# A change to a kernel

A Trainium2 kernel in raw Bass. Each change is traced through the code before it is run; then its result is given, and at the end why.

## The inputs

From the reference program:

~~~python
D_MODEL = 2048
BATCH = 1
SEQ = 128
DEPTH = 1
DEC_BATCH = 1
DEC_SEQ = 512
PAST_LEN = 256
GRID_W = 64
Q_BLOCK = 128
ROPE_THETA = 10000.0
EPS = 1e-6
H_A = 8
DK_A = 64
DV_A = 2 * DK_A
H_B = 8
KV_B = 2
DH_B = 128
G_B = H_B // KV_B
A_Q = H_A * 2 * DK_A
A_K = H_A * 2 * DK_A
A_V = H_A * DV_A
A_G = H_A * DV_A
B_Q = H_B * DH_B
B_K = KV_B * DH_B
B_V = KV_B * DH_B
B_G = H_B * DH_B
D_IN = A_Q + A_K + A_V + A_G + B_Q + B_K + B_V + B_G
D_MIX = A_V + B_Q
SPLIT_POINTS = [int(s) for s in np.cumsum([A_Q, A_K, A_V, A_G, B_Q, B_K, B_V])]
kernel_name = "hymba_diff_gqa_diffusion_step"
_drawn_inputs = setup_inputs
def setup_inputs(seed: int = 0) -> dict:
    key = jax.random.key(seed)
    ks = jax.random.split(key, 24)
    f = jnp.float32
    nrm = lambda k, s: jax.random.normal(k, s, f)
    d = D_MODEL
    return {
        "x_prompt": nrm(ks[0], (BATCH, SEQ, d)),
        "x_sample": nrm(ks[1], (DEC_BATCH, DEC_SEQ, d)),
        "cache_diff_k": nrm(ks[2], (DEC_BATCH, DEPTH, PAST_LEN, H_A, 2 * DK_A)),
        "cache_diff_v": nrm(ks[3], (DEC_BATCH, DEPTH, PAST_LEN, H_A, DV_A)),
        "cache_gqa_k": nrm(ks[4], (DEC_BATCH, DEPTH, PAST_LEN, KV_B, DH_B)),
        "cache_gqa_v": nrm(ks[5], (DEC_BATCH, DEPTH, PAST_LEN, KV_B, DH_B)),
        "c": nrm(ks[6], (DEC_BATCH, d)),
        "c_ctx": nrm(ks[7], (d,)),
        "w_ada": nrm(ks[8], (DEPTH, d, 3 * d)) * (0.5 * d ** -0.5),
        "b_ada": nrm(ks[9], (DEPTH, 3 * d)) * 0.02,
        "g_norm": 1.0 + 0.05 * nrm(ks[10], (DEPTH, d)),
        "w_in": nrm(ks[11], (DEPTH, d, D_IN)) * d ** -0.5,
        "lam_q1": nrm(ks[12], (DEPTH, H_A, DK_A)) * 0.1,
        "lam_k1": nrm(ks[13], (DEPTH, H_A, DK_A)) * 0.1,
        "lam_q2": nrm(ks[14], (DEPTH, H_A, DK_A)) * 0.1,
        "lam_k2": nrm(ks[15], (DEPTH, H_A, DK_A)) * 0.1,
        "subln_g": 1.0 + 0.05 * nrm(ks[16], (DEPTH, DV_A)),
        "q_norm_g": 1.0 + 0.05 * nrm(ks[17], (DEPTH, DH_B)),
        "k_norm_g": 1.0 + 0.05 * nrm(ks[18], (DEPTH, DH_B)),
        "w_out": nrm(ks[19], (DEPTH, D_MIX, d)) * D_MIX ** -0.5,
        "g_final": 1.0 + 0.05 * nrm(ks[20], (d,)),
    }
def setup_inputs(seed=0):
    import zlib
    import numpy as np
    out = dict(_drawn_inputs(seed))
    spreads = {}
    factors = {'cache_diff_k': 2.778,
     'cache_gqa_k': 8.0,
     'cache_gqa_v': 8.0,
     'lam_q1': 6.767,
     'lam_k1': 6.133,
     'lam_q2': 8.0,
     'lam_k2': 8.0,
     'subln_g': 8.0,
     'q_norm_g': 8.0}
    for name, (base, spread) in spreads.items():
        noise = np.random.default_rng([zlib.crc32(name.encode()), seed]).standard_normal(out[name].shape)
        drawn = base * np.exp(spread * noise) if base else spread * noise
        out[name] = __import__('jax').numpy.asarray(drawn.astype(out[name].dtype))
    for name, factor in factors.items():
        out[name] = (out[name] * factor).astype(out[name].dtype)
    return out
~~~

## The kernel

This version passes the check below. Parts that the changes do not touch are left out, as marked.

~~~python
import math
from contextlib import ExitStack
import numpy as np
import concourse.bass as bass
from concourse import mybir
F32 = mybir.dt.float32
F32R = mybir.dt.float32r
ALU = mybir.AluOpType
ACT = mybir.ActivationFunctionType
AX_X = mybir.AxisListType.X
P = 128
D_MODEL = 2048
KT = D_MODEL // P
TILES = 5
LAT = 4
PAST = 2
NKEY = (LAT + PAST) * P
H_A, DK_A = 8, 64
H_B, KV_B, DH = 8, 2, 128
NCOL = 512
LAM_INIT = 0.8 - 0.6 * math.exp(0.0)
EPS = 1e-6
GRID_W = 64
# ... lines 24 to 27 left out
KV_IT = 0
# ... lines 29 to 31 left out
OUTS = D_MODEL // NCOL
Y_LEFT = D_MODEL // 2
ITS = OUT_IT + OUTS
RING = 3
W_RING = 4
W_AHEAD = 3
RAW_RING = 2
# ... lines 39 to 41 left out
ADA_TILES = [2, 4, 4, 4, 2]
BLOCKS = len(ADA_TILES)
ADA_FIRST = [sum(ADA_TILES[:c]) for c in range(BLOCKS)]
ADA_LOADS = [2 * n for n in ADA_TILES]
ADA_LOAD0 = [sum(ADA_LOADS[:c]) for c in range(BLOCKS)]
HT_GROUPS = 4
KV_QK_STEP = 13
SPLIT_K = 6
SEGMENTS = [(KV_IT, 0, 2), (G_IT, 0, 2), (KV_IT, 2, SPLIT_K), (G_IT, 2, SPLIT_K), (KV_IT, SPLIT_K, KT), (G_IT, SPLIT_K, KT)]
SEGMENTS += [(it, 0, KT) for it in range(G_IT + 1, ITS)]
PARTS = 4
COPIED, ADDED, LAST_ADDED = (0, 1), (2, 3), (4, 5)
# ... lines 54 to 63 stand in the diff
    return TILES * (it + PARTS) + t + 1
MIX = list(range(H_A, H_A + H_B)) + list(range(H_A))
# ... lines 66 to 123 left out
        for piece, place in zip(flat, LAST_PLACES[s]):
# ... lines 125 to 129 left out
        elif piece[0] in ("V", "GT"):
# ... lines 131 to 142 left out
for _k in range(KT):
# ... lines 144 to 149 left out
for _cc in range(1, OUTS):
    _it = OUT_IT + _cc
    for _i, (_p, _s) in enumerate(GATE_PLACES[_cc]):
        GATE_SUMS[(OUT_IT + _p, _s)] = (_cc, [2 * _i, 2 * _i + 1])
    for _q, (_p, _s) in enumerate(GATE_LOAD_AT[_cc]):
# ... lines 155 to 172 stand in the diff
def count_turns():
    first, place, used = {}, [], [0] * (RING + TILES)
    def take(key, banks):
        first[key] = len(place)
        for b in banks:
            place.append((b, used[b]))
            used[b] += 1
    take("VEC", [2])
    def block(c):
        take(("ADA", c), [c % 2])
        take(("COLS", c), [c % 2])
    for i in range(TILES * HT_GROUPS):
        take(("HT", i), [RING + i % TILES])
    for c in range(BLOCKS):
        block(c)
    b = 0
    for it in range(ITS):
        for s in range(KT):
            if (it, s) in GATE_SUM_AT:
                take(("GATE", GATE_SUM_AT[(it, s)]), [0])
            for step in steps_at(it, s):
# ... lines 194 to 196 left out
                if step[:2] == ("QK", KV_IT):
                    take(step, [1, 2, 1, 2])
                    continue
                take(step, [(b + i) % RING for i in range(n)])
                b = (b + n) % RING
    return first, place
TURN, PLACE = count_turns()
def build(nc, x_prompt, x_sample, cache_diff_k, cache_diff_v, cache_gqa_k, cache_gqa_v, c, c_ctx, w_ada,
          b_ada, g_norm, w_in, lam_q1, lam_k1, lam_q2, lam_k2, subln_g, q_norm_g, k_norm_g, w_out, g_final,
          ropes_a, ropes_b, y_prompt, y_sample, new_dk, new_dv, new_gk, new_gv):
    w_in2 = w_in[0]
    w_out2 = w_out[0]
# ... lines 209 to 227 left out
    def place(name, shape, dt, start):
        size = 4 * int(np.prod(shape[1:]))
        return nc.alloc_sbuf_tensor_at(name, list(shape), dt, offset=start), start + size
    def new(name, shape, dt=F32):
# ... lines 232 to 238 stand in the diff
    w_hi = new("w_hi", [P, W_RING, NCOL], F32R)
    w_lo = new("w_lo", [P, W_RING, NCOL], F32R)
    w_raw = new("w_raw", [P, RAW_RING, 2, NCOL])
    r1 = region(4 * 12800)
    ada_raw, e = place("ada_raw", [P, ADA_RING, 2 * D_MODEL // 2], F32, r1)
    vec_rows, e = place("vec_rows", [96, P], F32, e)
# ... lines 245 to 251 left out
        for name, tiles, shape in attn:
# ... lines 253 to 259 left out
    pt_f, _ = place("pt_f", [P, NKEY], F32, pt0)
    v_f, _ = place("v_f", [P, 7, DH], F32, pt0 - 4 * 7 * 2 * DH)
# ... lines 262 to 264 left out
    r2 = region(4 * TILES * D_MODEL)
    x_sb, e = place("x_sb", [P, TILES, D_MODEL], F32, r2)
    zs, e = place("zs", [P, TILES, NCOL], F32, r2)
    x_add, _ = place("x_add", [P, TILES, NCOL], F32, r2)
    kv_raw, e = place("kv_raw", [P, 2, 2, 2 * DH], F32, e)
# ... lines 270 to 277 stand in the diff
    sq_o, e = place("sq_o", [P, 2, DH], F32, e)
    gate_acc0, e1 = place("gate_acc0", [P, 2, NCOL], F32, e)
    gate_raw0, e1 = place("gate_raw0", [P, NCOL], F32, e1)
    og, e = place("og", [P, TILES, 2 * DH], F32, e)
    assert max(e0, e1, e) <= r2 + 4 * TILES * D_MODEL
    y_junk, e0 = place("y_junk", [P, NCOL], F32, s0)
    gate_raw1, e0 = place("gate_raw1", [P, 2, 4, NCOL], F32, e0)
    gate_acc1, e0 = place("gate_acc1", [P, 2, NCOL], F32, e0)
    assert e0 <= e
    rs0 = region(4 * 2 * TILES * P)
    row_st, _ = place("row_st", [P, 2, TILES * P], F32, rs0)
    gate_b, _ = place("gate_b", [P, 2, NCOL], F32, rs0)
    rope_a = new("rope_a", [P, 2, LAT, DK_A // 2])
    rope_b = new("rope_b", [P, 2, LAT, DH // 2])
    ident = new("ident", [P, P])
    gate_sel = new("gate_sel", [P, 2, 2])
    norms = new("norms", [P, 3, DH])
    ada_rows = new("ada_rows", [P, 512])
    vec = new("vec", [P, 96])
    cs = new("cs", [P, 32])
    mod_a = new("mod_a", [P, KT, 2])
    mod_b = new("mod_b", [P, KT, 2])
# ... lines 300 to 305 left out
    with ExitStack() as ctx:
# ... lines 307 to 309 left out
        def sem(name):
            return ctx.enter_context(nc.semaphore(name))
        x_in = [sem(f"x_in{t}") for t in range(TILES)]
        vec_in, lam_in, rope_in, norm_in = sem("vec_in"), sem("lam_in"), sem("rope_in"), sem("norm_in")
        ada_in = [sem(f"ada_in{b}") for b in range(ADA_RING)]
        raw_in = [sem(f"raw_in{b}") for b in range(RAW_RING)]
# ... lines 316 to 321 stand in the diff
        w_hi_done, w_lo_done = sem("w_hi_done"), sem("w_lo_done")
        tile_done, z_full, z_free = sem("tile_done"), sem("z_full"), sem("z_free")
        bank_full = [sem(f"bank_full{b}") for b in range(RING + TILES)]
        bank_free = [sem(f"bank_free{b}") for b in range(RING + TILES)]
        act_chain, dve_chain, pool_chain = sem("act_chain"), sem("dve_chain"), sem("pool_chain")
        kv_in = sem("kv_in")
        qk_ready = sem("qk_ready")
        qk_hi_done = sem("qk_hi_done")
        v_hi_done, v_lo_done = sem("v_hi_done"), sem("v_lo_done")
        sq_ready, zr_ready, zn_ready = sem("sq_ready"), sem("zr_ready"), sem("zn_ready")
        g_exp, g_one, g_inv, g_ready = sem("g_exp"), sem("g_one"), sem("g_inv"), sem("g_ready")
        tail_done, max_ready, exp_done, p_ready = sem("tail_done"), sem("max_ready"), sem("exp_done"), sem("p_ready")
        pt_hi_done = sem("pt_hi_done")
        o_part, o_sq, o_rstd, og_ready = sem("o_part"), sem("o_sq"), sem("o_rstd"), sem("og_ready")
        gr_ready = sem("gr_ready")
        row_out, row_in = ([sem(f"row_{w}{b}") for b in range(2)] for w in ("out", "in"))
        o_hi_done, o_lo_done = sem("o_hi_done"), sem("o_lo_done")
# ... lines 339 to 346 left out
        def wait_full(eng, n):
            b, i = PLACE[n]
            eng.wait_ge(bank_full[b], i + 1)
        def wait_free(eng, n):
            b, i = PLACE[n]
            eng.wait_ge(bank_free[b], i + 1)
        def RB(n):
            return banks[PLACE[n][0]]
        def free_sem(n):
            return bank_free[PLACE[n][0]]
# ... lines 357 to 422 left out
        def zs_free(eng, it):
# ... lines 424 to 426 left out
            eng.wait_ge(state_out, STATE_DONE[it - 1])
            wait_free(eng, TURN[("QK", it - 1, 0)] + banks_of("QK", it - 1, 0) - 1)
        def wait_outputs(eng, a, t):
            if group_kind(a) == "G":
                wait_free(eng, TURN[("GT", a, t)])
            elif group_kind(a) == "D":
                eng.wait_ge(og_ready, before(OG_DONE, a) + t + 1)
# ... lines 434 to 437 left out
        def ada_slot(m):
            c_, _ = ada_place(m)
            ks = 8 // ADA_TILES[c_]
            return ada_raw[:, m % ADA_RING, :].rearrange("p (k u n) -> p k u n", k=ks, u=2), ks
        def load_w(eng, j):
            it, s = ORDER[2 * j]
            if j >= RAW_RING:
                eng.wait_ge(w_lo_done, 2 * (j - RAW_RING) + 2)
            dst = w_raw[:, j % RAW_RING]
            landed = (raw_first if j < EARLY_PAIRS else raw_in)[j % RAW_RING]
            if D_IT <= it < OUT_IT:
                for u in range(2):
                    eng.dma_start(dst[:, u, :].rearrange("p (s c) -> p s c", s=4),
                                  wa_v[it - D_IT, :, s + u]).then_inc(landed, 16)
                return
            if it == KV_IT:
                for u in range(2):
                    eng.dma_start(dst[:, u, :], w_v[:, s + u, KB0:KB0 + NCOL]).then_inc(landed, 16)
            elif it < D_IT:
                for u, c0 in enumerate((QB0, GB0)):
                    c0 += 2 * DH * (it - G_IT)
                    eng.dma_start(dst[:, :, 2 * DH * u:2 * DH * (u + 1)],
                                  w_v[:, s:s + 2, c0:c0 + 2 * DH]).then_inc(landed, 16)
            else:
                c0 = NCOL * (it - OUT_IT)
# ... lines 463 to 480 stand in the diff
                    c_, e = ada_place(m)
                    if e == ADA_LOADS[c_] - 1:
                        wait_full(sp, TURN[("ADA", c_)])
                    else:
                        sp.wait_ge(ada_used, m - c_ + 1)
                c_, e = ada_place(n)
                dst, ks = ada_slot(n)
                w = P * ADA_TILES[c_]
                for u in range(2):
# ... lines 490 to 499 stand in the diff
            for t in range(TILES):
                dst = y_prompt[0] if t == 0 else y_sample[0, P * (t - 1):P * t, :]
                sp.wait_ge(y_left, t + 1)
                sp.dma_start(dst[:, 0:Y_LEFT], y_sb[:, t, 0:Y_LEFT]).then_inc(y_out, 16)
                if t < TILES - 1:
                    sp.wait_ge(y_right, t + 1)
                    sp.dma_start(dst[:, Y_LEFT:], y_sb[:, t, Y_LEFT:]).then_inc(y_out, 16)
            sp.wait_ge(y_out, 32 * TILES)
        @block.tensor
        def _(pe):
            def claim(n):
                b, i = PLACE[n]
                if i:
                    pe.wait_ge(bank_free[b], i)
                return banks[b]
            def filled(ins, n):
                ins.then_inc(bank_full[PLACE[n][0]], 1)
# ... lines 517 to 526 left out
            def modulation(c_, e):
                m = ADA_LOAD0[c_] + e
                n = TURN[("ADA", c_)]
                bank = claim(n) if e == 0 else RB(n)
                pe.wait_ge(ada_in[m % ADA_RING], 32 * (m // ADA_RING + 1))
                src, ks = ada_slot(m)
                w = P * ADA_TILES[c_] // 2
                for k in range(ks):
                    for j in range(4):
                        ins = pe.matmul(bank[32 * j:32 * j + 2, 0:w], csv[:, ks * e + k, :],
                                        src[:, k, 1 - j // 2, w * (j % 2):w * (j % 2 + 1)],
                                        start=(e == 0 and k == 0), stop=(e == ADA_LOADS[c_] - 1 and k == ks - 1))
                if e < ADA_LOADS[c_] - 1:
                    ins.then_inc(ada_used, 1)
                else:
                    filled(ins, n)
# ... lines 543 to 561 stand in the diff
                        modulation(c_, e)
                    else:
                        columns(c_)
            def project_tile(q, t):
                (_, k0, k1), s, b = SEGMENTS[SEG_OF[q]], ORDER[q][1], q % W_RING
                tok = slice(P * t, P * (t + 1))
                return split_matmul(z_ps[:, t, :], xt_hi[:, s, tok], xt_lo[:, s, tok], w_hi[:, b, :],
                                    w_lo[:, b, :], start=(s == k0), stop=(s == k1 - 1))
            def project(q, after):
# ... lines 571 to 587 stand in the diff
                    elif t == TILES - 1:
                        ins.then_inc(tile_done, 1)
                    after(t)
            def transpose(bank, col, src):
                return pe.transpose(bank[:, col:col + P], src, ident[:, :])
            def step_qk(a, part):
# ... lines 594 to 599 left out
                bank = claim(n)
# ... lines 601 to 616 left out
            def s_pair(n, t, tails):
                q0 = P * (t - 1) if t else LAT * P
                rows = [slice(DK_A * c_, DK_A * (c_ + 1)) for c_ in range(2)]
# ... lines 620 to 662 left out
            def step_t(a, t, part):
# ... lines 664 to 666 left out
                bank = claim(turn)
# ... lines 668 to 671 left out
            def step_v(a, t):
# ... lines 673 to 676 left out
                bank = claim(n)
                tiles = [(0, 0)] if t == 0 else [(j, j + 1) for j in range(LAT + PAST)]
# ... lines 679 to 693 left out
            def step_gt(a, t):
                n = TURN[("GT", a, t)]
                pe.wait_ge(gr_ready, n_step(a, t) + 1)
                bank = claim(n)
# ... lines 698 to 700 left out
            def step_o(a, part):
# ... lines 702 to 704 left out
                bank = claim(n)
# ... lines 706 to 708 left out
            def step_gate(cc):
                n = TURN[("GATE", cc)]
                bank = claim(n)
# ... lines 712 to 714 left out
                for r in range(2):
                    for j in range(4):
# ... lines 717 to 728 stand in the diff
                    for kind, a, tile, part in pieces[t]:
                        if kind == "QK":
                            step_qk(a, part)
                        elif kind == "S":
# ... lines 733 to 744 left out
            for t in range(TILES):
                for q in range(len(ORDER) - W_RING, len(ORDER)):
                    if t == 0:
                        pe.wait_ge(w_lo_done, q + 1)
                    ins = project_tile(q, t)
                ins.then_inc(z_full, 1)
        @block.scalar
        def _(act):
# ... lines 753 to 781 stand in the diff
                    act.wait_ge(raw_first[j % RAW_RING], 32 * (j // RAW_RING + 1))
                else:
                    act.wait_ge(raw_in[j % RAW_RING], 32 * ((j - EARLY_PAIRS) // RAW_RING + 1))
                if kg >= W_RING:
# ... lines 786 to 792 stand in the diff
                copy(zs[:, t, :], z_ps[:, t, :]).then_inc(z_free, 1)
            def v_hi(a):
# ... lines 795 to 797 left out
                act.wait_ge(z_free, z_turn(a, TILES - 1))
                if g == "D":
                    copy(v_f[:, 0:TILES, :], zs[:, :, 2 * DH:3 * DH]).then_inc(v_lo_done, 1)
                    act.wait_ge(kv_in, KV_LOADED[a])
                    copy(v_f[:, TILES:, :], kv_raw[:, 1, :, 0:DH]).then_inc(v_lo_done, 1)
                    return
                for c_ in range(N_VH[a]):
                    v0 = (2 * DH if g == "D" else 2 * DH + DH * c_)
                    copy(v_hl[c_][:, 0:TILES, 0:DH], zs[:, :, v0:v0 + DH]).then_inc(v_hi_done, 1)
                act.wait_ge(kv_in, KV_LOADED[a])
                for c_ in range(N_VH[a]):
                    copy(v_hl[c_][:, TILES:, 0:DH], kv_raw[:, 1, :, DH * c_:DH * (c_ + 1)]).then_inc(v_hi_done, 1)
# ... lines 810 to 820 left out
            def scores_out(a, t):
# ... lines 822 to 824 left out
                if group_kind(a) == "D":
                    for c_ in range(2):
                        wait_full(act, n + c_)
                        kn = 512 if t else P
                        copy(s_sb[:, t % 2, c_, 0:kn], RB(n + c_)[:, 0:kn],
                             scale=DK_A ** -0.5).then_inc(free_sem(n + c_), 1)
                    if t:
                        wait_full(act, n + 2)
                        copy(s_sb[:, t % 2, :, 512:NKEY], RB(n + 2)[:, :].rearrange("p (c k) -> p c k", c=2),
                             scale=DK_A ** -0.5).then_inc(free_sem(n + 2), 1)
                    return
                for c_ in range(2):
                    for k0, kn in [(0, P)] if t == 0 else [(0, 512), (512, 256)]:
                        wait_full(act, n)
                        copy(s_sb[:, t % 2, c_, k0:k0 + kn], RB(n)[:, 0:kn],
                             scale=stat[:, 1, 2 * t + c_:2 * t + c_ + 1]).then_inc(free_sem(n), 1)
# ... lines 841 to 857 left out
            def o_low(a, t):
# ... lines 859 to 866 left out
                if group_kind(a) == "D":
                    copy(o_sum[:, t % 2, 0:DH], RB(n)[:, 0:DH]).then_inc(free_sem(n), 1)
# ... lines 869 to 879 left out
            def rows_out(a):
                n = TURN[("O", a, 0)]
                for c_ in range(heads(a)):
                    r = before(ROW_DONE, a) + c_
                    if r < N_SPILL:
# ... lines 885 to 891 stand in the diff
                        copy(row_st[:, c_, 0:P], RB(n + 1)[:, 0:P]).then_inc(free_sem(n + 1), 1)
                    else:
                        wait_tile(act, KT * OUT_IT - 1)
                        wait_full(act, n)
                        copy(xt_hi[:, r, P:], RB(n)[:, 0:LAT * P]).then_inc(o_hi_done, 1)
                        wait_full(act, n + 1)
                        copy(xt_hi[:, r, 0:P], RB(n + 1)[:, 0:P]).then_inc(o_hi_done, 1)
                    n += 2
            def row_hi(r):
                act.wait_ge(row_in[r % 2], 16 * (r // 2 + 1))
                wait_tile(act, KT * (OUT_IT - 1) + r)
                copy(xt_hi[:, r, :], row_st[:, r % 2, :]).then_inc(o_hi_done, 1)
# ... lines 904 to 910 left out
            def final_scale(t):
                cols = y_sb[:, t, 0:Y_LEFT]
                act.wait_ge(y_rstd, t + 1)
# ... lines 914 to 926 stand in the diff
                if seg_start(q) and SEG_OF[q] - 1 in COPIED:
                    z_part(SEG_OF[q] - 1, TILES - 1)
                if s == 0 and G_IT + 1 < it <= OUT_IT:
# ... lines 930 to 935 stand in the diff
                    act.wait_ge(lam_ready, 1)
# ... lines 937 to 985 left out
            act.dma_start(y_sample[0, P * (LAT - 1):P * LAT, Y_LEFT:], y_sb[:, TILES - 1, Y_LEFT:]).then_inc(y_out, 16)
        @block.vector
        def _(dve):
# ... lines 989 to 992 left out
            dve.tensor_copy(vec[:, :], RB(n)[:, 0:96]).then_inc(free_sem(n), 1)
# ... lines 994 to 997 left out
            dve.tensor_tensor(cs[:, :], vec[:, 0:32], cs_t[:, :], ALU.mult).then_inc(cs_ready, 1)
# ... lines 999 to 1005 stand in the diff
            def modulation_columns(c_):
                n = TURN[("COLS", c_)]
                wait_full(dve, n)
                kts = ADA_TILES[c_]
                k0, halves = ADA_FIRST[c_], kts // 2
                cols = RB(n)[:, 0:P * halves].rearrange("p (h j q) -> p h j q", h=halves, j=4)
                def tiles_of(mod, h):
                    return mod[:, k0:k0 + kts, :].rearrange("p (j h) r -> p h j r", j=2)[:, h]
                def vec_of(first, h):
                    of_h = vec[:, first + k0:first + k0 + kts].rearrange("p (j h) -> p h j", j=2)[:, h]
                    return of_h.unsqueeze(2).broadcast_to([P, 2, 2])
                for h in range(halves):
                    ins = dve.scalar_tensor_tensor(tiles_of(mod_a, h), cols[:, h, 0:2, 0:2], 1.0, vec_of(48 + KT, h),
                                                   ALU.add, ALU.add)
                link(ins)
                for h in range(halves):
                    ins = dve.tensor_tensor(tiles_of(mod_b, h), cols[:, h, 2:4, 0:2], vec_of(48, h), ALU.add)
                ins.then_inc(free_sem(n), 1)
# ... lines 1024 to 1035 stand in the diff
                    link(dve.tensor_tensor(lam_raw[i][:, 0, :], lam_raw[i][:, 0, :], lam_raw[i][:, 1, :], ALU.mult))
                for i in range(2):
# ... lines 1038 to 1044 left out
                link(dve.tensor_tensor(lam[:, 0, :], lam[:, 3, :], lam[:, 2, :], ALU.subtract))
                link(dve.tensor_scalar(lam[:, 1, :], lam[:, 0, :], -LAM_INIT, None, ALU.add))
# ... lines 1047 to 1058 stand in the diff
                dve.tensor_tensor(w_lo[:, b, :], w_raw[:, kg // 2 % RAW_RING, kg % 2, :], w_hi[:, b, :].bitcast(F32),
                                  ALU.subtract).then_inc(w_lo_done, 1)
            def z_add(g, t):
# ... lines 1062 to 1065 left out
                dve.wait_ge(z_full, TILES * g + t + 1)
                dve.tensor_tensor(zs[:, t, :] if g in LAST_ADDED else part, z_ps[:, t, :], part, ALU.add
                                  ).then_inc(z_free, 1)
            def norm_sums(a):
                dve.wait_ge(z_free, z_turn(a, TILES - 1))
# ... lines 1071 to 1077 left out
            def rotate(a):
# ... lines 1079 to 1088 left out
                    dve.wait_ge(zn_ready, a + 1)
                ng, half_d, tab = (4, DK_A // 2, rope_a) if g == "D" else (2, DH // 2, rope_b)
# ... lines 1091 to 1097 stand in the diff
                dve.tensor_tensor(tmp[2], x1, sin, ALU.mult)
                link(dve.tensor_tensor(tmp[3], x2, cos, ALU.mult))
                link(dve.tensor_tensor(x1, tmp[0], tmp[1], ALU.subtract))
                dve.tensor_tensor(x2, tmp[2], tmp[3], ALU.add).then_inc(qk_ready, 1)
            def v_lo(a):
# ... lines 1103 to 1106 left out
                for c_ in range(N_VH[a]):
                    v0 = (2 * DH if g == "D" else 2 * DH + DH * c_)
                    dve.wait_ge(v_hi_done, done + c_ + 1)
                    dve.tensor_tensor(v_hl[c_][:, 0:TILES, DH:], zs[:, :, v0:v0 + DH],
                                      v_hl[c_][:, 0:TILES, 0:DH].bitcast(F32), ALU.subtract).then_inc(v_lo_done, 1)
# ... lines 1112 to 1212 left out
            def gate_rows_out(cc):
# ... lines 1214 to 1217 left out
                for j in range(4):
                    rows = slice(32 * j, 32 * j + 2)
# ... lines 1220 to 1243 left out
            def gate_sums(cc, ks):
                for k in ks:
# ... lines 1246 to 1257 left out
                    for r in range(2):
                        weight = cs[:, KT * r + k:KT * r + k + 1]
                        if k == 0:
                            ins = dve.tensor_scalar(acc[:, r, :], src, weight, None, ALU.mult)
# ... lines 1262 to 1276 stand in the diff
                    z_add(SEG_OF[q] - 1, TILES - 1)
                if it > OUT_IT and s == 0:
# ... lines 1279 to 1363 left out
        def _(pool):
            link = linker(pool, pool_chain)
            link(pool.memset(half[:, :], -0.5))
            pool.memset(ident[:, :], 0.0).then_inc(id_set, 1)
# ... lines 1368 to 1371 left out
                link(pool.tensor_scalar(out, in_, 1.0 / mean_of, EPS, ALU.mult, ALU.add))
                return pool.tensor_tensor(out, out, half[:, 0:n], ALU.pow)
# ... lines 1374 to 1383 stand in the diff
                        pool.dma_start(norms[:, i, :], v_.broadcast_to([P, DH])).then_inc(norm_in, 16)
                    pool.dma_start(rope_a[:, :, :, :], ropes_a).then_inc(rope_in, 16)
                    pool.dma_start(rope_b[:, :, :, :], ropes_b).then_inc(rope_in, 16)
            def load_lambda():
                wait_full(pool, TURN[("ADA", BLOCKS - 1)])
# ... lines 1389 to 1498 left out
            for it, s in ORDER:
# ... lines 1500 to 1524 left out
                if (it, c_step) == (G_IT, 4):
                    pool.wait_ge(qk_ready, G_IT)
                    bias = b_ada[:, 2 * D_MODEL:].rearrange("a (c j n) -> a c j n", c=OUTS, j=4)
# ... lines 1528 to 1584 left out
def rope_table(rot_dim):
# ... lines 1586 to 1589 left out
    rows = (token // GRID_W).astype(np.float32)[:, None] * inv_freq
# ... lines 1591 to 1610 left out
~~~

## The check

Each version is built for the chip and then run in the instruction-level simulator with its race detector on. The run must end, and the outputs must be finite and agree with the reference within bounds. A version can fail by a data race, a semaphore race, a deadlock, NaN or inf, wrong values, a read of memory that it has not written, or a refusal by the build. The simulator fills memory that was never written with NaN and refuses most reads of bytes that still belong to an earlier tile.

## Change 1, to the kernel above

~~~diff
--- before.py
+++ after.py
@@ -54,10 +54,16 @@
 ORDER = [(it, s) for it, k0, k1 in SEGMENTS for s in range(k0, k1)]
 SEG_OF = [g for g, (it, k0, k1) in enumerate(SEGMENTS) for s in range(k0, k1)]
 EARLY_PAIRS = (SPLIT_K + KT) // 2
+OPEN = 4
+FIRST_TILES, LATER_TILES = (0, 1, 2), (3, 4)
+OPEN_UNITS = [(q, t) for tiles in (FIRST_TILES, LATER_TILES) for q in range(OPEN) for t in tiles]
+OPEN_Z = [(SEG_OF[q], t) for q, t in OPEN_UNITS if q % 2]
 def seg_start(q):
     return q == 0 or SEG_OF[q] != SEG_OF[q - 1]
 def seg_end(q):
     return q == len(ORDER) - 1 or SEG_OF[q] != SEG_OF[q + 1]
+def z_count(g, t):
+    return OPEN_Z.index((g, t)) + 1 if g < 2 else TILES * g + t + 1
 def chore_step(it, s):
     return s - SPLIT_K if it == G_IT else s
 def z_turn(it, t):
@@ -155,18 +161,18 @@
         GATE_LOADS.setdefault((OUT_IT + _p, _s), []).append((_cc, _q))
     GATE_SUM_AT[(_it, GATE_OUT[_cc])] = GATE_ROWS_AT[(_it, GATE_OUT[_cc])] = GATE_OUT_AT[(_it, GATE_OUT[_cc] + 1)] = _cc
 def ada_slots(c):
-    n = ADA_LOADS[c]
-    if c == 1:
-        return [(3 * e + 1) // 2 for e in range(n)]
-    return [16 + 7 * (ADA_LOAD0[c] - ADA_LOAD0[2] + e) // 2 for e in range(n)]
+    return [TILES * OPEN + 13 * (ADA_LOAD0[c] - ADA_LOAD0[2] + e) // 4 for e in range(ADA_LOADS[c])]
+OPEN_ADA = {5: [0], 8: [1], 11: [2], 13: [5], 15: [6], 16: [7]}
+OPEN_HT_ADA = {1: 3, 3: 4}
+OPEN_COLS = 18
 ADA_PIECES, MOD_AT = {}, {}
-for _c in range(1, BLOCKS):
+for _c in range(2, BLOCKS):
     for _e, _i in enumerate(ada_slots(_c)):
         ADA_PIECES.setdefault(_i, []).append(("ADA", _c, _e))
     ADA_PIECES.setdefault(ada_slots(_c)[-1] + 2, []).append(("COLS", _c, 0))
     MOD_AT[ada_slots(_c)[-1] // TILES] = _c
-H_AT, _q = {}, 0
-for _k in range(1, KT):
+H_AT, _q = {}, OPEN - 1
+for _k in range(2, KT):
     H_AT[_q] = _k
     _c = max(c for c in range(BLOCKS) if ADA_FIRST[c] <= min(_k + 1, KT - 1))
     _q = max([_q + 1] + [q for q, c in MOD_AT.items() if c == _c])
@@ -232,7 +238,7 @@
         return place(name, shape, dt, region(4 * int(np.prod(shape[1:]))))[0]
     x0 = region(4 * KT * TILES * P)
     xt_hi, _ = place("xt_hi", [P, KT, TILES * P], F32R, x0)
-    x_junk, _ = place("x_junk", [P, D_MODEL], F32, x0)
+    x_junk, _ = place("x_junk", [P, D_MODEL], F32, x0 + 4 * (KT * TILES * P - D_MODEL))
     x0 = region(4 * KT * TILES * P)
     xt_lo, _ = place("xt_lo", [P, KT, TILES * P], F32R, x0)
     xn_t, _ = place("xn_t", [P, KT, TILES * P], F32, x0)
@@ -270,8 +276,9 @@
     s0 = e
     s_sb, e = place("s_sb", [P, 2, 2, NKEY], F32, e)
     rope_t, _ = place("rope_t", [P, 4, LAT * NCOL // 4], F32, s0)
-    sq_k, _ = place("sq_k", [P, TILES, 2 * DH], F32, s0)
-    part_g, e0 = place("part_g", [P, TILES, NCOL], F32, e)
+    part_g, _ = place("part_g", [P, TILES, NCOL], F32, s0)
+    rope_k, e0 = place("rope_k", [P, 4, LAT * NCOL // 4], F32, e)
+    sq_k, e0 = place("sq_k", [P, TILES, 2 * DH], F32, e0)
     sg, e = place("sg", [P, TILES, 2 * DH], F32, e)
     sq_q, _ = place("sq_q", [P, TILES, 2 * DH], F32, pt0)
     o_sum, e = place("o_sum", [P, 2, 2 * DH], F32, e)
@@ -316,6 +323,7 @@
         raw_first = [sem(f"raw_first{b}") for b in range(RAW_RING)]
         ada_used = sem("ada_used")
         id_set = sem("id_set")
+        mod_rows = sem("mod_rows")
         cs_step, cs_ready, mod_ready = sem("cs_step"), sem("cs_ready"), sem("mod_ready")
         x_sq, x_rstd, x_hat = sem("x_sq"), sem("x_rstd"), sem("x_hat")
         h_mod, h_hi, h_lo = sem("h_mod"), sem("h_hi"), sem("h_lo")
@@ -463,18 +471,16 @@
                 for u in range(2):
                     eng.dma_start(dst[:, u, :], wo_v[:, MIX[s + u], c0:c0 + NCOL]).then_inc(landed, 16)
         def h_copies(eng_copy, eng, t, odd):
+            for g in range(odd, HT_GROUPS, 2):
+                h_copy(eng_copy, eng, t, g)
+        def h_copy(eng_copy, eng, t, g):
             per = KT // HT_GROUPS
-            for g in range(odd, HT_GROUPS, 2):
-                n = TURN[("HT", HT_GROUPS * t + g)]
-                wait_full(eng, n)
-                eng_copy(xn_t[:, per * g:per * (g + 1), P * t:P * (t + 1)],
-                         RB(n)[:, :].rearrange("p (k q) -> p k q", k=per)).then_inc(free_sem(n), 1)
+            n = TURN[("HT", HT_GROUPS * t + g)]
+            wait_full(eng, n)
+            eng_copy(xn_t[:, per * g:per * (g + 1), P * t:P * (t + 1)],
+                     RB(n)[:, :].rearrange("p (k q) -> p k q", k=per)).then_inc(free_sem(n), 1)
         @block.sync
         def _(sp):
-            sp.dma_start(vec_rows[0:16, :], c[0].rearrange("(k q) -> k q", q=P)).then_inc(vec_in, 16)
-            sp.dma_start(vec_rows[16:32, :], c_ctx.rearrange("(k q) -> k q", q=P)).then_inc(vec_in, 16)
-            sp.dma_start(vec_rows[32:48, :], g_norm[0].rearrange("(k q) -> k q", q=P)).then_inc(vec_in, 16)
-            sp.dma_start(vec_rows[48:96, :], b_ada[0].rearrange("(k q) -> k q", q=P)).then_inc(vec_in, 16)
             def load_ada(n):
                 m = n - ADA_RING
                 if m >= 0:
@@ -490,10 +496,17 @@
                     c0 = D_MODEL * u + P * ADA_FIRST[c_]
                     sp.dma_start(dst[:, :, u, :], ada_p[:, ks * e:ks * (e + 1), c0:c0 + w]
                                  ).then_inc(ada_in[n % ADA_RING], 16)
-            for t in range(TILES):
+            def load_x(t):
                 src = x_prompt[0] if t == 0 else xs_v[:, t - 1, :]
                 sp.dma_start(x_sb[:, t, :], src).then_inc(x_in[t], 16)
-            for n in range(sum(ADA_LOADS)):
+            for t in FIRST_TILES:
+                load_x(t)
+            for n in range(ADA_LOADS[0]):
+                load_ada(n)
+            for j, t in enumerate(LATER_TILES):
+                load_w(sp, j)
+                load_x(t)
+            for n in range(ADA_LOADS[0], sum(ADA_LOADS)):
                 load_ada(n)
             for j in range(EARLY_PAIRS, ITS * KT // 2):
                 load_w(sp, j)
@@ -543,19 +556,19 @@
             def columns(c_):
                 n = TURN[("COLS", c_)]
                 wait_free(pe, TURN[("ADA", c_)])
+                pe.wait_ge(mod_rows, c_ + 1)
                 bank = claim(n)
                 for h in range(ADA_TILES[c_] // 2):
                     ins = pe.transpose(bank[:, P * h:P * (h + 1)], ada_rows[:, P * h:P * (h + 1)], ident[:, :])
                 filled(ins, n)
-            def h_transposes(t):
+            def h_transposes(t, g):
                 pe.wait_ge(x_hat, t + 1)
-                for g in range(HT_GROUPS):
-                    n = TURN[("HT", HT_GROUPS * t + g)]
-                    bank = claim(n)
-                    for u in range(KT // HT_GROUPS):
-                        kt = KT // HT_GROUPS * g + u
-                        ins = pe.transpose(bank[:, P * u:P * (u + 1)], x_sb[:, t, P * kt:P * (kt + 1)], ident[:, :])
-                    filled(ins, n)
+                n = TURN[("HT", HT_GROUPS * t + g)]
+                bank = claim(n)
+                for u in range(KT // HT_GROUPS):
+                    kt = KT // HT_GROUPS * g + u
+                    ins = pe.transpose(bank[:, P * u:P * (u + 1)], x_sb[:, t, P * kt:P * (kt + 1)], ident[:, :])
+                filled(ins, n)
             def input_pieces(q, t):
                 for kind, c_, e in ADA_PIECES.get(TILES * q + t, []):
                     if kind == "ADA":
@@ -571,17 +584,15 @@
                 it, s = ORDER[q]
                 pe.wait_ge(w_lo_done, q + 1)
                 if it == 0:
-                    pe.wait_ge(h_lo, s + 1)
+                    pe.wait_ge(h_lo, s + 3)
                 if it == OUT_IT and s < N_SPILL:
                     pe.wait_ge(o_lo_done, s + 1)
                 elif it == OUT_IT:
                     for u in range(2):
                         wait_free(pe, TURN[("O", OUT_IT - KT + s, 0)] + u)
                 for t in range(TILES):
-                    if q == 0:
-                        pe.wait_ge(bank_free[RING + t], HT_GROUPS)
-                    elif seg_start(q):
-                        pe.wait_ge(z_free, TILES * (SEG_OF[q] - 1) + t + 1)
+                    if seg_start(q):
+                        pe.wait_ge(z_free, z_count(SEG_OF[q] - 1, t))
                     ins = project_tile(q, t)
                     if seg_end(q):
                         ins.then_inc(z_full, 1)
@@ -717,12 +728,41 @@
                         ins = pe.matmul(bank[32 * j:32 * j + 2, 0:P], gate_sel[:, r, :], acc[:, r, P * j:P * (j + 1)],
                                         start=(r == 0), stop=(r == 1))
                 filled(ins, n)
-            for t in range(TILES):
-                h_transposes(t)
+            def open_unit(u):
+                q, t = OPEN_UNITS[u]
+                it, s = ORDER[q]
+                pe.wait_ge(w_lo_done, q + 1)
+                if it == KV_IT:
+                    pe.wait_ge(h_lo, s + 1 + (2 if t in LATER_TILES else 0))
+                if q == 0:
+                    pe.wait_ge(bank_free[RING + t], HT_GROUPS)
+                elif seg_start(q):
+                    pe.wait_ge(z_free, z_count(SEG_OF[q] - 1, t))
+                ins = project_tile(q, t)
+                if seg_end(q):
+                    ins.then_inc(z_full, 1)
+                elif t == TILES - 1:
+                    ins.then_inc(tile_done, 1)
+                for e in OPEN_ADA.get(u, []):
+                    modulation(1, e)
+                if u == OPEN_COLS:
+                    columns(1)
+            for t in FIRST_TILES:
+                for g in range(HT_GROUPS):
+                    h_transposes(t, g)
             for e in range(ADA_LOADS[0]):
                 modulation(0, e)
             columns(0)
-            for q, (it, s) in enumerate(ORDER[:-W_RING]):
+            for u in range(OPEN * len(FIRST_TILES)):
+                open_unit(u)
+            for g in range(HT_GROUPS):
+                for t in LATER_TILES:
+                    h_transposes(t, g)
+                if g in OPEN_HT_ADA:
+                    modulation(1, OPEN_HT_ADA[g])
+            for u in range(OPEN * len(FIRST_TILES), OPEN * TILES):
+                open_unit(u)
+            for q, (it, s) in list(enumerate(ORDER[:-W_RING]))[OPEN:]:
                 pieces = pieces_at(it, s)
                 def between(t):
                     input_pieces(q, t)
@@ -753,29 +793,50 @@
             link = linker(act, act_chain)
             def copy(out, in_, **kw):
                 return act.activation(out, in_, ACT.Copy, **kw)
+            act.dma_start(vec_rows[0:16, :], c[0].rearrange("(k q) -> k q", q=P)).then_inc(vec_in, 16)
+            act.dma_start(vec_rows[16:32, :], c_ctx.rearrange("(k q) -> k q", q=P)).then_inc(vec_in, 16)
+            act.dma_start(vec_rows[32:48, :], g_norm[0].rearrange("(k q) -> k q", q=P)).then_inc(vec_in, 16)
+            act.dma_start(vec_rows[48:96, :], b_ada[0].rearrange("(k q) -> k q", q=P)).then_inc(vec_in, 16)
             wait_free(act, TURN["VEC"])
             act.activation(cs_t[:, :], vec[:, 0:32], ACT.Exp, scale=-1.0).then_inc(cs_step, 1)
-            for t in range(TILES):
+            def x_squares(t):
                 act.wait_ge(x_in[t], 16)
                 if t:
                     act.wait_ge(x_sq, t)
                 act.activation(x_junk[:, :], x_sb[:, t, :], ACT.Square, accum_out=stat[:, 0, t:t + 1]).then_inc(x_sq, 1)
-                if t >= 2:
-                    h_copies(copy, act, t - 2, 0)
-            for t in range(TILES - 2, TILES):
-                h_copies(copy, act, t, 0)
+            for t in FIRST_TILES:
+                x_squares(t)
+                if t:
+                    h_copies(copy, act, t - 1, 0)
+            h_copies(copy, act, FIRST_TILES[-1], 0)
+            def modulation_rows(c_):
+                n = TURN[("ADA", c_)]
+                wait_full(act, n)
+                for j in (2, 3):
+                    rows, w = slice(32 * j, 32 * j + 2), P * ADA_TILES[c_] // 2
+                    ins = copy(ada_rows[rows, 0:w], RB(n)[rows, 0:w])
+                ins.then_inc(mod_rows, 1)
+            def modulated(kt, tok, r):
+                act.activation(row_st[:, kt % 2, tok], xn_t[:, kt, tok], ACT.Identity,
+                               bias=mod_b[:, kt, r:r + 1], scale=mod_a[:, kt, r:r + 1]).then_inc(h_mod, 1)
+            def modulate_first(kt):
+                act.wait_ge(mod_ready, 1)
+                if kt == 0:
+                    for i in (2, 1):
+                        wait_free(act, TURN[("HT", len(FIRST_TILES) * HT_GROUPS - i)])
+                modulated(kt, slice(P, P * len(FIRST_TILES)), 0)
+                modulated(kt, slice(0, P), 1)
+            def modulate_later(kt):
+                if kt == 0:
+                    for i in (2, 1):
+                        wait_free(act, TURN[("HT", TILES * HT_GROUPS - i)])
+                modulated(kt, slice(P * len(FIRST_TILES), None), 0)
             def modulate(kt):
                 if kt in ADA_FIRST:
                     act.wait_ge(mod_ready, ADA_FIRST.index(kt) + 1)
-                if kt == 0:
-                    for i in (2, 1):
-                        wait_free(act, TURN[("HT", TILES * HT_GROUPS - i)])
-                if kt >= 2:
-                    act.wait_ge(h_lo, kt - 1)
-                act.activation(row_st[:, kt % 2, P:], xn_t[:, kt, P:], ACT.Identity,
-                               bias=mod_b[:, kt, 0:1], scale=mod_a[:, kt, 0:1]).then_inc(h_mod, 1)
-                act.activation(row_st[:, kt % 2, 0:P], xn_t[:, kt, 0:P], ACT.Identity,
-                               bias=mod_b[:, kt, 1:2], scale=mod_a[:, kt, 1:2]).then_inc(h_mod, 1)
+                act.wait_ge(h_lo, kt + 1)
+                modulated(kt, slice(P, None), 0)
+                modulated(kt, slice(0, P), 1)
             def split_w(kg):
                 j = kg // 2
                 if j < EARLY_PAIRS:
@@ -786,7 +847,7 @@
                     wait_tile(act, kg - W_RING)
                 copy(w_hi[:, kg % W_RING, :], w_raw[:, j % RAW_RING, kg % 2, :]).then_inc(w_hi_done, 1)
             def z_part(g, t):
-                act.wait_ge(z_full, TILES * g + t + 1)
+                act.wait_ge(z_full, z_count(g, t))
                 copy(part_of(SEGMENTS[g][0])[:, t, :], z_ps[:, t, :]).then_inc(z_free, 1)
             def z_out(it, t):
                 act.wait_ge(z_full, z_turn(it, t))
@@ -885,7 +946,7 @@
                         if a > G_IT:
                             act.wait_ge(row_out[c_], 16 * (a - G_IT))
                         else:
-                            act.wait_ge(h_lo, KT)
+                            act.wait_ge(h_lo, KT + 2)
                         wait_full(act, n)
                         copy(row_st[:, c_, P:], RB(n)[:, 0:LAT * P]).then_inc(free_sem(n), 1)
                         wait_full(act, n + 1)
@@ -914,13 +975,34 @@
                 if t == 0:
                     act.wait_ge(y_weighted, OUTS - 1)
                 copy(cols, cols, scale=stat[:, 1, t:t + 1]).then_inc(y_left, 1)
+            modulation_rows(0)
             for kg in range(2):
                 split_w(kg)
-            modulate(0)
-            for kg in range(2, W_AHEAD):
+            modulate_first(0)
+            modulate_first(1)
+            x_squares(LATER_TILES[0])
+            for kg in range(2, OPEN):
                 split_w(kg)
+            for t in FIRST_TILES:
+                z_part(0, t)
+            x_squares(LATER_TILES[1])
+            for t in FIRST_TILES:
+                z_part(1, t)
+            for g in (0, 2):
+                for t in LATER_TILES:
+                    h_copy(copy, act, t, g)
+            modulate_later(0)
+            modulate_later(1)
+            split_w(OPEN)
+            for t in LATER_TILES:
+                z_part(0, t)
+            split_w(OPEN + 1)
+            modulation_rows(1)
+            split_w(OPEN + 2)
+            z_part(1, LATER_TILES[0])
+            modulate(2)
             late = []
-            for q, (it, s) in enumerate(ORDER):
+            for q, (it, s) in list(enumerate(ORDER))[OPEN:]:
                 c_step = chore_step(it, s)
                 old, late = late, steps_at(it, s)
                 kg = q + W_AHEAD
@@ -930,6 +1012,8 @@
                     z_out(it - 1, TILES - 1)
                 if kg < ITS * KT:
                     split_w(kg)
+                if q in MOD_AT:
+                    modulation_rows(MOD_AT[q])
                 if q in H_AT:
                     modulate(H_AT[q])
                 if it == G_IT and s == KT - 5:
@@ -999,7 +1083,7 @@
             def modulation_rows(c_):
                 n = TURN[("ADA", c_)]
                 wait_full(dve, n)
-                for j in range(4):
+                for j in range(2):
                     rows, w = slice(32 * j, 32 * j + 2), P * ADA_TILES[c_] // 2
                     ins = dve.tensor_copy(ada_rows[rows, 0:w], RB(n)[rows, 0:w])
                 ins.then_inc(free_sem(n), 1)
@@ -1024,12 +1108,14 @@
                 for h in range(halves):
                     ins = dve.tensor_tensor(tiles_of(mod_a, h), tiles_of(mod_a, h), vec_of(32, h), ALU.mult)
                 ins.then_inc(mod_ready, 1)
-            for t in range(TILES):
+            def x_scale(t):
                 dve.wait_ge(x_rstd, t + 1)
                 dve.tensor_scalar(x_sb[:, t, :], x_sb[:, t, :], stat[:, 1, t:t + 1], None, ALU.mult).then_inc(x_hat, 1)
+            for t in FIRST_TILES:
+                x_scale(t)
                 if t:
                     h_copies(dve.tensor_copy, dve, t - 1, 1)
-            h_copies(dve.tensor_copy, dve, TILES - 1, 1)
+            h_copies(dve.tensor_copy, dve, FIRST_TILES[-1], 1)
             def minus_lambda():
                 dve.wait_ge(lam_in, 64)
                 for i in range(2):
@@ -1047,12 +1133,18 @@
             def weigh_norm():
                 dve.wait_ge(norm_in, 48)
                 link(dve.tensor_scalar(norms[:, 0, :], norms[:, 0, :], 1.0 - LAM_INIT, None, ALU.mult))
+            def split_tokens(kt, tok, mods, n):
+                dve.wait_ge(h_mod, mods)
+                dve.tensor_copy(xt_hi[:, kt, tok], row_st[:, kt % 2, tok]).then_inc(h_hi, 1)
+                dve.wait_ge(h_hi, n)
+                dve.tensor_tensor(xt_lo[:, kt, tok], row_st[:, kt % 2, tok], xt_hi[:, kt, tok].bitcast(F32),
+                                  ALU.subtract).then_inc(h_lo, 1)
+            def split_first(kt):
+                split_tokens(kt, slice(0, P * len(FIRST_TILES)), 2 * kt + 2, kt + 1)
+            def split_later(kt):
+                split_tokens(kt, slice(P * len(FIRST_TILES), None), kt + 5, kt + 3)
             def split_h(kt):
-                dve.wait_ge(h_mod, 2 * kt + 2)
-                dve.tensor_copy(xt_hi[:, kt, :], row_st[:, kt % 2, :]).then_inc(h_hi, 1)
-                dve.wait_ge(h_hi, kt + 1)
-                dve.tensor_tensor(xt_lo[:, kt, :], row_st[:, kt % 2, :], xt_hi[:, kt, :].bitcast(F32),
-                                  ALU.subtract).then_inc(h_lo, 1)
+                split_tokens(kt, slice(None), 2 * kt + 4, kt + 3)
             def split_w(kg):
                 dve.wait_ge(w_hi_done, kg + 1)
                 b = kg % W_RING
@@ -1091,7 +1183,7 @@
                 zz = zs[:, 1:, 0:2 * DH].rearrange("p t (g u d) -> p t g u d", g=ng, u=2)
                 x1, x2 = zz[:, :, :, 0, :], zz[:, :, :, 1, :]
                 cos, sin = (tab[:, u].unsqueeze(2).broadcast_to([P, LAT, ng, half_d]) for u in range(2))
-                tmp = [rope_t[:, u, :].rearrange("p (t g d) -> p t g d", t=LAT, g=ng) for u in range(4)]
+                tmp = [(rope_k if g == "KV" else rope_t)[:, u, :].rearrange("p (t g d) -> p t g d", t=LAT, g=ng) for u in range(4)]
                 dve.wait_ge(rope_in, 32)
                 dve.tensor_tensor(tmp[0], x1, cos, ALU.mult)
                 dve.tensor_tensor(tmp[1], x2, sin, ALU.mult)
@@ -1262,15 +1354,29 @@
                         else:
                             ins = dve.scalar_tensor_tensor(acc[:, r, :], src, weight, acc[:, r, :], ALU.mult, ALU.add)
                     ins.then_inc(gate_summed, 1)
-            for kg in range(2):
-                split_w(kg)
             modulation_rows(0)
             modulation_columns(0)
-            split_h(0)
-            for kg in range(2, W_AHEAD):
-                split_w(kg)
+            split_w(0)
+            split_first(0)
+            split_w(1)
+            split_first(1)
+            split_w(2)
+            x_scale(LATER_TILES[0])
+            split_w(3)
+            x_scale(LATER_TILES[1])
+            for g in (1, 3):
+                for t in LATER_TILES:
+                    h_copy(dve.tensor_copy, dve, t, g)
+            split_later(0)
+            split_later(1)
+            split_w(OPEN)
+            split_w(OPEN + 1)
+            modulation_rows(1)
+            split_w(OPEN + 2)
+            modulation_columns(1)
+            split_h(2)
             late = []
-            for q, (it, s) in enumerate(ORDER):
+            for q, (it, s) in list(enumerate(ORDER))[OPEN:]:
                 c_step = chore_step(it, s)
                 kg = q + W_AHEAD
                 if seg_start(q) and SEG_OF[q] - 1 in ADDED + LAST_ADDED:
@@ -1374,10 +1480,7 @@
             for t in range(TILES):
                 pool.wait_ge(x_sq, t + 1)
                 inv_root(stat[:, 1, t:t + 1], stat[:, 0, t:t + 1], 1, D_MODEL).then_inc(x_rstd, 1)
-                if t == 2:
-                    load_w(pool, 0)
-            wait_full(pool, TURN[("ADA", 0)])
-            for j in range(1, EARLY_PAIRS):
+            for j in range(2, EARLY_PAIRS):
                 load_w(pool, j)
                 if j == 5:
                     for i, v_ in enumerate((subln_g, q_norm_g, k_norm_g)):
~~~

### Trace

1. Hunks in order.
- ORDER hunk: adds `OPEN`, `OPEN_UNITS`, `OPEN_Z`, `z_count` (counts on `z_full`, `z_free`).
- `ada_slots`, `OPEN_ADA`, `H_AT`: new slots for ADA block 1 and for modulation.
- `x_junk` moves to the tail of `xt_hi`.
- `part_g` moves to `s0`; `rope_k` is new; `sq_k` moves behind it.
- `mod_rows` is a new semaphore.
- `h_copy` is split out of `h_copies`; the `vec_rows` loads move from SP to ACT; SP interleaves x, ADA and two `load_w`.
- PE: `columns` waits on `mod_rows`; `h_transposes(t, g)`; `project` waits on `h_lo >= s + 3` and `z_count`; `open_unit` and the new opening order over PSUM banks 3 to 7.
- ACT: `x_squares`, `modulation_rows`, `modulate_first`/`modulate_later`, new opening.
- ACT `rows_out`: `h_lo` wait becomes `KT + 2`.
- DVE: `modulation_rows` takes two of four row groups; `split_tokens`; new opening.
- `rotate` uses `rope_k` for KV.
- Pool: loads start at pair 2, without the `ADA 0` wait.

2. `z_count`. ORDER begins q0 = (KV,0), q1 = (KV,1), q2 = (G,0), q3 = (G,1). `OPEN_Z` is (0,0),(0,1),(0,2),(1,0),(1,1),(1,2),(0,3),(0,4),(1,3),(1,4). PE increments `z_full` at q1 and q3 in that order. ACT's `z_part` calls are (0,0..2),(1,0..2),(0,3),(0,4),(1,3), then (1,4) at q = 4 in the loop. The counts 1 to 10 match; the next segment resumes at 5*2+1 = 11.

3. `h_mod`, `h_hi`, `h_lo`. `h_mod` reaches 2 and 4 by `modulate_first`, 5 and 6 by `modulate_later`, 8 by `modulate(2)`. DVE waits 2, 4, `kt + 5` = 5, 6, and `2*kt + 4` = 8 for kt = 2. `h_lo` is then 1, 2, 3, 4, 5, ending at 18 = `KT + 2`. `project` for s = 2 waits 5, for s = 15 waits 18. `modulate(2)` reuses `row_st` half 0 after `h_lo >= 3`, which covers both splits of kt 0. These close.

4. Space in region `r2` (40960 bytes). `zs` 0..10240, `kv_raw` to 14336 = `s0`. `part_g` is 14336..24576, inside x tiles 0 to 2 (tile 3 starts at 24576), so x tiles 3 and 4 survive the first `z_part` copies. `s_sb` ends at 26624; `rope_k` 26624..34816; `sq_k` to 39936. The assert on `e0` holds.

5. `x_junk` starts at element 8192 of `xt_hi`, that is kt 12, token 512. Only kt 0 and 1 are split before the late squares. The chain `x_sq`, `x_rstd`, `x_scale` orders those squares before DVE's later split of kt 12. `xn_t` shares bytes with `xt_lo`, but the first split writes tokens 0..383 and the later copies write 384..639. Disjoint.

6. ADA rows. DVE reads partitions of groups 0 and 1, ACT those of groups 2 and 3: different quadrants of one bank, which the Trainium skill's PSUM page states run clean at once. The bank is freed by DVE alone, but `columns` claims it only after `pe.wait_ge(mod_rows, c_ + 1)`, so ACT's read is covered.

7. HT banks. `take(("HT", i), [RING + i % TILES])` gives, per bank:
- bank 3: HT 0, 5, 10, 15
- bank 4: HT 1, 6, 11, 16
- bank 5: HT 2, 7, 12, 17
- bank 6: HT 3, 8, 13, 18
- bank 7: HT 4, 9, 14, 19

No hunk changes `count_turns`. PE's new order for the later tiles is 12, 16, 13, 17, 14, 18, 15, 19; within each bank the order is still rising, so `claim` has consistent counts.

8. Does `open_unit(0)` find its bank count? Before it, PE runs `for t in FIRST_TILES: for g in range(HT_GROUPS): h_transposes(t, g)`, n = `HT_GROUPS * t + g`, so HT 0 to 11 only. Frees on bank 3 come from HT 0, 5, 10: three. Bank 4: HT 1, 6, 11: three. Bank 5: HT 2, 7: two.

Unit 0 is q = 0, t = 0, and executes `if q == 0: pe.wait_ge(bank_free[RING + t], HT_GROUPS)`, that is `bank_free[3] >= 4`. The value available is 3.

9. Can anything else raise `bank_free[3]`? VEC is on bank 2, ADA and COLS on 0 or 1, GATE on 0, and the printed step turns use `[1, 2, 1, 2]` or `% RING`. `z_ps` releases go to `z_free`. A few lines of step turns are left out, but every step is issued by PE inside the main loop, after the opening. The fourth free of bank 3 is HT 15, by DVE's `h_copy(..., 3, 3)`. It waits on `wait_full`, which PE's `h_transposes(3, 3)` must raise, and that transpose stands after all 12 first units in PE's own stream.

So PE waits for an increment that only its own later instruction can cause. In the former order all 20 transposes preceded q = 0 and the count was four on every bank.

10. The other engines. ACT gets through `modulate_first`, `x_squares(3)` and `split_w(3)`, then waits in `z_part(0, 0)` for `z_full >= 1`, which needs unit 3. DVE finishes `x_scale(3)` and waits in `x_scale(4)` for `x_rstd >= 5`, which needs `x_squares(4)`, placed behind ACT's wait. Nothing moves PE. Loads cannot help, since no DMA increments `bank_free`.

11. Were the wait passable, another fault follows. HT 12 claims bank 5 by `bank_free[5] >= 2`, while `z_ps[:, 2]` shares that bank (the `q == 0` wait ties tile t to bank `RING + t`) and may still be unread by `z_part(1, 2)`, which signals only `z_free`. HT 16 does the same to bank 4. That would be a PSUM race, but PE never reaches it.

12. Early accesses before the stop. `w_raw` pairs 0 and 1 are loaded by SP, two increments of 16 each, and ACT's wait of 32 matches. Pool's pair 2 waits `w_lo_done >= 2`. `modulate_first(0)` waits for HT 10 and 11 to be freed, so the `xn_t` tokens it reads are written. No race shows before unit 0.

13. Weighing. The stop at `bank_free[3] >= 4` occurs on every schedule and precedes the possible bank race of step 11. The forecast is a hang in the opening, with PE stuck on its first projection.

Verdict before the run: it deadlocks (chance of passing: 3 in 100).

### Result

The version deadlocked.

~~~text
DeadlockException: Deadlock detected!
simulate(): machine quiescent with 28 timeline(s) still parked — deadlock:
  core 0 I-10787: parked on SemWait { wait: SyncWait { sync_type: semaphore, id: 126, ant_name: Some("x_rstd"), wait_mode: sem_ge_imm, wait_value: Some(5), wait_reg: None }, receive_overhead_ns: 7 }
  core 0 I-13302: parked on SemWait { wait: SyncWait { sync_type: semaphore, id: 125, ant_name: Some("x_sq"), wait_mode: sem_ge_imm, wait_value: Some(5), wait_reg: None }, receive_overhead_ns: 35 }
[cut]
~~~

## Trying a fix

Steps 8 and 9 found the fault, and step 10 explains both messages: DVE's `x_rstd` >= 5 and Pool's `x_sq` >= 5 await ACT's stalled late square. Tiles 3 and 4 must transpose only through banks 6 and 7, which also removes step 11's hazard.

~~~diff
--- before.py
+++ after.py
@@ -57,4 +57,6 @@
 OPEN = 4
 FIRST_TILES, LATER_TILES = (0, 1, 2), (3, 4)
+HT_BANKS = [RING + (i % TILES if i < HT_GROUPS * len(FIRST_TILES) else i // HT_GROUPS)
+            for i in range(TILES * HT_GROUPS)]
 OPEN_UNITS = [(q, t) for tiles in (FIRST_TILES, LATER_TILES) for q in range(OPEN) for t in tiles]
 OPEN_Z = [(SEG_OF[q], t) for q, t in OPEN_UNITS if q % 2]
@@ -189,5 +191,5 @@
         take(("COLS", c), [c % 2])
     for i in range(TILES * HT_GROUPS):
-        take(("HT", i), [RING + i % TILES])
+        take(("HT", i), [HT_BANKS[i]])
     for c in range(BLOCKS):
         block(c)
@@ -736,5 +738,5 @@
                     pe.wait_ge(h_lo, s + 1 + (2 if t in LATER_TILES else 0))
                 if q == 0:
-                    pe.wait_ge(bank_free[RING + t], HT_GROUPS)
+                    pe.wait_ge(bank_free[RING + t], HT_BANKS.count(RING + t))
                 elif seg_start(q):
                     pe.wait_ge(z_free, z_count(SEG_OF[q] - 1, t))
~~~

Banks 3 to 7 now carry 3, 3, 2, 6 and 6 transposes. The waits of units 0 to 2 count only earlier HT 0 to 11, and later transposes avoid the open banks 3 to 5. For HT 12 to 19, banks 6 and 7 alternate ACT and DVE copies in rising order, so claims progress. Left-out uses of the old bank map, or space reuse first reached now, remain risks, but the printed counts close. Chance of passing: 84 in 100.

The patched version stopped with an error in the simulator.

~~~text
RuntimeError: Attempt to update semaphore #117 raw_first0 in software dma but it must start at 0 and instead its value is 32
~~~

### A second try, on top of the first

The first cause held: Pool must pass `x_sq` >= 5 before it loads pair 2, so ACT passed its first three `z_part(0, t)` calls and PE its first projections. That deadlock hid a second fault. A semaphore must be 0 when a software DMA first updates it. `load_w(sp, j)` now sends pair 0 through SP, with two DMAs of 16 on `raw_first0`, hence the value 32; Pool's `for j in range(2, EARLY_PAIRS)` then issues pair 2 on the same semaphore. The change set this off by moving the first pairs from Pool to SP. Pair 1 and pair 3 share `raw_first1` in the same way. SP's two pairs need semaphores of their own, and ACT's waits must follow: 32 for each of them, and `32 * (j // RAW_RING)` for Pool's.

~~~diff
--- before.py
+++ after.py
@@ -324,4 +324,5 @@
         raw_in = [sem(f"raw_in{b}") for b in range(RAW_RING)]
         raw_first = [sem(f"raw_first{b}") for b in range(RAW_RING)]
+        raw_open = [sem(f"raw_open{b}") for b in range(RAW_RING)]
         ada_used = sem("ada_used")
         id_set = sem("id_set")
@@ -455,5 +456,5 @@
                 eng.wait_ge(w_lo_done, 2 * (j - RAW_RING) + 2)
             dst = w_raw[:, j % RAW_RING]
-            landed = (raw_first if j < EARLY_PAIRS else raw_in)[j % RAW_RING]
+            landed = (raw_open if j < RAW_RING else raw_first if j < EARLY_PAIRS else raw_in)[j % RAW_RING]
             if D_IT <= it < OUT_IT:
                 for u in range(2):
@@ -842,6 +843,8 @@
             def split_w(kg):
                 j = kg // 2
-                if j < EARLY_PAIRS:
-                    act.wait_ge(raw_first[j % RAW_RING], 32 * (j // RAW_RING + 1))
+                if j < RAW_RING:
+                    act.wait_ge(raw_open[j], 32)
+                elif j < EARLY_PAIRS:
+                    act.wait_ge(raw_first[j % RAW_RING], 32 * (j // RAW_RING))
                 else:
                     act.wait_ge(raw_in[j % RAW_RING], 32 * ((j - EARLY_PAIRS) // RAW_RING + 1))
~~~

Pool now starts both `raw_first` semaphores from 0, and pairs 2 to 10 reach 32, 64 and so on, as ACT waits. Pair 2 still follows `w_lo_done` >= 2, so the buffers stay ordered, and `raw_in` keeps its counts. Two more semaphores should fit. The later transposes and the early reuse of space on the left-out lines had not all run, so a third hidden fault is the main risk. Chance of passing: 82 in 100.

The patched version passed the check.

The run confirms that both faults are gone; the patched version was not run on a chip. Together the patches cure them, and no run tested the first alone to its end. "Must transpose only through banks 6 and 7" is too strong: any bank that holds no open or unread projection and no open modulation group serves, with matching counts. "Need semaphores of their own" also is: `raw_in` would serve with ACT's counts raised.

## Why change 1 failed

The deciding rule, from the code, is that a wait cannot depend on a later instruction of its own queue. In the base kernel all twenty transposes preceded q = 0, so each of banks 3 to 7 had all its frees to come from instructions already issued. A chip would hang too.

The second fault has its own rule, from the simulator's refusal and the Trainium skill's page on DMA: a semaphore must be 0 at its first use by a software DMA, and here it is Pool's software DMA that counts. In the base kernel Pool loaded every early pair, so no other queue had raised those semaphores first.

The trace in hindsight. Steps 8 and 9 decided the first fault, though step 9 leaned slightly on left-out step turns. Step 10 placed the stalled late square. Step 11's bank race follows from the code but was not run. The patched version lacks it, since HT 12 to 19 use banks 6 and 7. Step 12 checked the counts of SP's pairs 0 and 1 and the wait of Pool's pair 2 for `w_lo_done` >= 2, but not that both queues use `raw_first`. The first try's run showed that this sharing is itself refused, even though Pool waits for `w_lo_done` >= 2.

To carry over. When a batch of PSUM transposes is split around the first matmuls, recount each bank's frees available at every fixed-count wait, and check that no later transpose reuses a bank holding an open projection. When loads move to another queue, check also that each semaphore is still 0 when a software DMA first updates it.
